# A change to a kernel

A Trainium2 kernel in raw Bass. Each change is traced through the code before it is run; then its result is given, and at the end why.

## The inputs

From the reference program:

~~~python
D_MODEL = 2048
BATCH = 1
SEQ = 256
DEPTH = 1
N_META = 16
GLA_HEADS = 4
GLA_KDIM = D_MODEL // 2
GLA_VDIM = D_MODEL
GLA_DK = GLA_KDIM // GLA_HEADS
GLA_DV = GLA_VDIM // GLA_HEADS
GLA_GATE_RANK = 16
GLA_GATE_TAU = 16.0
GLA_CHUNK = 64
MLA_HEADS = D_MODEL // 128
MLA_Q_LORA = D_MODEL // 4
MLA_KV_LORA = D_MODEL // 4
MLA_NOPE = 128
MLA_ROPE = 64
MLA_QK = MLA_NOPE + MLA_ROPE
MLA_V = 128
ROPE_THETA = 10000.0
Q_BLOCK = 128
FF_HIDDEN = -(-(8 * D_MODEL) // (3 * 256)) * 256
EPS = 1e-6
IN_SPLITS = (GLA_KDIM, GLA_KDIM, GLA_VDIM, GLA_VDIM, GLA_GATE_RANK,
             MLA_Q_LORA, MLA_KV_LORA, MLA_ROPE, D_MODEL, D_MODEL)
N_IN = sum(IN_SPLITS)
kernel_name = "hybrid_gla_mla_gated_block"
_drawn_inputs = setup_inputs
def setup_inputs(seed: int = 0) -> dict:
    key = jax.random.key(seed)
    ks = jax.random.split(key, 20)
    f32 = jnp.float32
    def nrm(k, shape, fan_in):
        return jax.random.normal(k, shape, f32) * (fan_in ** -0.5)
    def gain(k, shape):
        return 1.0 + 0.02 * jax.random.normal(k, shape, f32)
    return {
        "x": jax.random.normal(ks[0], (BATCH, SEQ, D_MODEL), f32),
        "meta_tokens": jax.random.normal(ks[1], (N_META, D_MODEL), f32),
        "norm1_g": gain(ks[2], (DEPTH, D_MODEL)),
        "w_in": nrm(ks[3], (DEPTH, D_MODEL, N_IN), D_MODEL),
        "gla_gate_w2": nrm(ks[4], (DEPTH, GLA_GATE_RANK, GLA_KDIM), GLA_GATE_RANK),
        "gla_gate_b": 0.1 * jax.random.normal(ks[5], (DEPTH, GLA_KDIM), f32),
        "gla_onorm_g": gain(ks[6], (DEPTH, GLA_DV)),
        "w_branch_a": nrm(ks[7], (DEPTH, GLA_VDIM, D_MODEL), GLA_VDIM),
        "q_a_norm_g": gain(ks[8], (DEPTH, MLA_Q_LORA)),
        "w_uq": nrm(ks[9], (DEPTH, MLA_Q_LORA, MLA_HEADS * MLA_QK), MLA_Q_LORA),
        "kv_a_norm_g": gain(ks[10], (DEPTH, MLA_KV_LORA)),
        "w_ukv": nrm(ks[11], (DEPTH, MLA_KV_LORA, MLA_HEADS * (MLA_NOPE + MLA_V)), MLA_KV_LORA),
        "q_norm_g": gain(ks[12], (DEPTH, MLA_QK)),
        "k_norm_g": gain(ks[13], (DEPTH, MLA_QK)),
        "w_branch_b": nrm(ks[14], (DEPTH, MLA_HEADS * MLA_V, D_MODEL), MLA_HEADS * MLA_V),
        "w_out": nrm(ks[15], (DEPTH, D_MODEL, D_MODEL), D_MODEL),
        "norm2_g": gain(ks[16], (DEPTH, D_MODEL)),
        "w_gate_up": nrm(ks[17], (DEPTH, D_MODEL, 2 * FF_HIDDEN), D_MODEL),
        "w_down": nrm(ks[18], (DEPTH, FF_HIDDEN, D_MODEL), FF_HIDDEN),
    }
def setup_inputs(seed=0):
    import zlib
    import numpy as np
    out = dict(_drawn_inputs(seed))
    spreads = {}
    factors = {'norm1_g': 3.769,
     'gla_gate_b': 3.622,
     'gla_onorm_g': 7.954,
     'q_a_norm_g': 8.0,
     'kv_a_norm_g': 8.0,
     'q_norm_g': 8.0,
     'k_norm_g': 8.0,
     'norm2_g': 13.071}
    for name, (base, spread) in spreads.items():
        noise = np.random.default_rng([zlib.crc32(name.encode()), seed]).standard_normal(out[name].shape)
        drawn = base * np.exp(spread * noise) if base else spread * noise
        out[name] = __import__('jax').numpy.asarray(drawn.astype(out[name].dtype))
    for name, factor in factors.items():
        out[name] = (out[name] * factor).astype(out[name].dtype)
    return out
~~~

## The kernel

This version passes the check below. Parts that the changes do not touch are left out, as marked.

~~~python
from contextlib import ExitStack
import numpy as np
import concourse.bass as bass
from concourse import mybir
F32 = mybir.dt.float32
F32R = mybir.dt.float32r
I32 = mybir.dt.int32
ACT = mybir.ActivationFunctionType
ALU = mybir.AluOpType
P = 128
D = 2048
META = 16
SEQ = 256
L = META + SEQ
KT = D // P
EPS = 1e-6
GLA_HEADS, DK, DV, RANK, TAU, CHUNK = 4, 256, 512, 16, 16.0, 64
HEADS, LORA, NOPE, ROPE, DVM = 16, 512, 128, 64, 128
QK = NOPE + ROPE
LT = LORA // P
FF = 5632
FT = FF // P
NEG = -1e30
LN_EXP = "natural_log_exp_and_others"
C_Q, C_K, C_V, C_R = 0, 1024, 2048, 4096
C_LR = 6144
C_CQ = C_LR + RANK
C_CKV = C_CQ + LORA
C_KR = C_CKV + LORA
C_ZA = C_KR + ROPE
C_ZB = C_ZA + D
PANEL = 2048
RAW, SPL = 4, 2
PAIRS = HEADS // 2
P_LAT = 1
P_MLA, N_MLA = P_LAT + 8, 4
P_GLA, N_GLA = P_MLA + N_MLA * PAIRS, 12
P_MRG, N_MRG = P_GLA + N_GLA * GLA_HEADS, 12
P_OUT, N_OUT = P_MRG + N_MRG * 4, 4
P_FF, N_FF = P_OUT + N_OUT * 4, 4
P_DN, N_DN = P_FF + N_FF * (FF // 256), 4
PANELS = P_DN + N_DN * (FT // 4)
G_1, G_2, G_O, G_QA, G_KVA, G_QN, G_QR, G_KN, G_KR, G_B, G_ALL = 0, 16, 32, 36, 40, 44, 45, 46, 47, 48, 56
TOK = ((0, META), (META, META + P), (META + P, L))
def wait(eng, sem, value):
    if isinstance(value, int) and value <= 0:
        return
    eng.wait_ge(sem, value)
class Chain:
    def __init__(self, eng, sem):
        self.eng, self.sem, self.total, self.base, self.k = eng, sem, 0, 0, 0
    def link(self, ins):
        self.k += 1
        ins.then_inc(self.sem, 1)
        self.eng.wait_ge(self.sem, self.base + self.k)
    def enter(self, turn, per):
        self.close()
        self.base, self.per = turn * per + self.total, per
    def leave(self, turns):
        assert self.k == self.per, (self.k, self.per)
        self.total += turns * self.per
        self.base, self.k = self.total, 0
    def close(self):
        self.total += self.k
        self.base, self.k = self.total, 0
def build(nc, x, meta, w_in, w2, w_a, w_uq, w_ukv, w_b, w_out, w_gu, w_dn, gains, consts, out):
    ctx = ExitStack()
    with ctx:
        def sem(name):
            return ctx.enter_context(nc.semaphore(name))
        BASE = 16512
        top = [0]
        def put(name, shape, dt=F32, at=None):
            size = -(-4 * int(np.prod(shape[1:])) // 32) * 32
            if at is None:
                at = top[0]
                top[0] += size
            return nc.alloc_sbuf_tensor_at(name, list(shape), dt, offset=BASE + at)
# ... lines 79 to 81 left out
        ident = put("ident", [P, P])
# ... lines 83 to 92 left out
        inchunk = put("inchunk", [P, P], I32)
# ... lines 94 to 151 left out
        top[0] = work
        o_gla = put("o_gla", [P, KT, SEQ])
        gx = put("gx", [P, 2, L])
        gl = put("gl", [P, 2, L])
        gb = put("gb", [P, 2, L])
        eb = put("eb", [P, 2, L])
        enb = put("enb", [P, 2, L])
        vT = gx
        kf = gl
        qd = put("qd", [P, 2, SEQ])
        ke = put("ke", [P, 2, L])
        kd = put("kd", [P, 2, L])
        kdn0 = put("kdn0", [P, DK])
        kdn = put("kdn", [P, 3, DK])
        va0 = put("va0", [P, DV])
        va = put("va", [P, 2, DV])
        am = put("am", [P, 2, P])
        st = put("st", [P, 4, 2, DV])
        osq = put("osq", [P, 4, SEQ])
        sr = put("sr", [P, 4, SEQ])
        ro = enb[:, 0, 0:SEQ]
        end_gla = top[0]
        o_lo_m = put("o_lo_m", [P, KT, SEQ], F32R, at=mixers)
        m_lo = put("m_lo", [P, KT, SEQ], F32R, at=mixers + 4 * KT * SEQ)
        o_lo_g = put("o_lo_g", [P, KT, SEQ], F32R, at=work)
        top[0] = work + 4 * KT * SEQ
        o_hi_m = put("o_hi_m", [P, KT, SEQ], F32R)
# ... lines 179 to 195 left out
        for name, end in (("mla", end_mla), ("lat", end_lat), ("x", end_x), ("gla", end_gla), ("mrg", end_mrg), ("ff", end_ff)):
# ... lines 197 to 203 left out
        psum = ctx.enter_context(nc.psum_tensor("psum", [P, 8, 512], F32))
        def pair(b, n):
            return psum[:, b:b + 2, 0:n]
        raw_in = [sem(f"raw_in{s}") for s in range(RAW)]
# ... lines 208 to 212 left out
        def after(p0, per, i, j):
            return i * (2 * per) + 2 * (p0 + j + 1)
        def raw_value(p0, per, i, j):
            p = p0 + j
            return i * (16 * per // RAW) + 16 * (p // RAW + 1)
        def slot(p0, j, n):
            return (p0 + j) % n
        UQ_PARTS = ((0, NOPE, 0), (NOPE, QK, LT * 2 * NOPE))
        def uq_part(t, a, b, at, from_raw):
            if from_raw:
                return t[:, 0:LT * 2 * QK].rearrange("p (k h c) -> p k h c", k=LT, h=2)[:, :, :, a:b]
            return t[:, at:at + LT * 2 * (b - a)].rearrange("p (k h c) -> p k h c", k=LT, h=2)
        S = {}
        def s(name):
            if name not in S:
                S[name] = sem(name)
            return S[name]
        FREE = {"pe": ("norm_sums", "o_added", "p_turned"),
                "act": ("sr_out", "o_out", "ro_done"),
                "dve": ("x2_out0", "x2_out1", "af_done", "gated", "merged", "a_lo_done")}
        def free_at_start(eng, owner):
            for name in FREE[owner]:
                eng.sem_inc(s(name), 1)
        @block.sync
        def _(sp):
            def load(p0, per, i, j, dst, src):
                if p0 + j >= RAW:
                    sp.wait_ge(lo_done, after(p0, per, i, j) - 2 * RAW)
                sp.dma_start(dst, src).then_inc(raw_in[slot(p0, j, RAW)], 16)
            def wide(p0, per, i, j, w, row0, col0):
                dst = raw[slot(p0, j, RAW)][:, :].rearrange("p (k c) -> p k c", k=8)
                src = w[row0:row0 + 8 * P, :].rearrange("(k p) c -> p k c", p=P)[:, :, bass.ds(col0, 256)]
                load(p0, per, i, j, dst, src)
            sp.dma_start(ident[:, :], consts["ident"]).then_inc(s("ident_in"), 16)
            sp.dma_start(xm[:, :], meta).then_inc(s("xm_in"), 16)
            xv = x.rearrange("o (t p) d -> p (o t) d", p=P)
# ... lines 249 to 255 left out
            def latent(j):
                wide(P_LAT, 8, 0, j, w_in, (j % 2) * 8 * P, (C_CKV, C_CQ)[j // 4] + 256 * (j // 2 % 2))
# ... lines 258 to 266 left out
            def load_uq(i, j, col):
                load(P_MLA, N_MLA, i, j, raw[slot(P_MLA, j, RAW)][:, 0:LT * 2 * QK].rearrange("p (k c) -> p k c", k=LT),
                     uq[:, :, bass.ds(col, 2 * QK)])
            def load_ukv(i, j, col):
                load(P_MLA, N_MLA, i, j, raw[slot(P_MLA, j, RAW)][:, :].rearrange("p (k c) -> p k c", k=LT),
                     ukv[:, :, bass.ds(col, 512)])
# ... lines 273 to 282 left out
            with sp.Fori(0, GLA_HEADS) as i:
                for j, col in enumerate((C_K, C_Q)):
                    for kh in range(2):
                        wide(P_GLA, N_GLA, i, 2 * j + kh, w_in, kh * 8 * P, i * DK + col)
                    if j == 0:
                        sp.wait_ge(s("kr_dup"), 1)
                        sp.dma_start(w2h[:, :], w2[:, bass.ds(i * DK, DK)]).then_inc(s("w2_in"), 16)
                for b in range(2):
                    for kh in range(2):
# ... lines 292 to 325 left out
        def _(pool):
            own = Chain(pool, pool_own)
            def mult(o, a):
                return nc.gpsimd.tensor_tensor(o, a, a, ALU.mult)
# ... lines 330 to 364 left out
            own.leave(4)
            nc.gpsimd.tensor_tensor(ssum[:, 0, :], ssum[:, 0, :], ssum[:, 1, :], ALU.add).then_inc(s("x2_sum"), 1)
            pool.wait_ge(s("r2_done"), 1)
            with pool.Fori(0, FF // 256) as i:
# ... lines 369 to 371 left out
        def _(act):
            own = Chain(act, act_own)
            free_at_start(act, "act")
            A = nc.scalar.activation
            def split(p0, per, i, j, n=PANEL, uq=False):
# ... lines 377 to 380 left out
                for half in range(2):
                    if p0 + j >= SPL:
                        act.wait_ge(used, after(p0, per, i, j) - 2 * SPL - 1 + half)
                    if uq:
                        part = UQ_PARTS[half]
                        A(uq_part(hi, *part, False), uq_part(src, *part, True), ACT.Copy).then_inc(hi_done, 1)
                    else:
                        cols = slice(half * n // 2, (half + 1) * n // 2)
                        A(hi[:, cols], src[:, cols], ACT.Copy).then_inc(hi_done, 1)
            def panel_over(p0, per, i, j, uq=False):
                split(p0, per, i, j + SPL, uq=uq)
                act.wait_ge(used, after(p0, per, i, j))
            def rstd(o, sums, n):
                own.link(A(o, sums, ACT.Ln, bias=EPS, scale=1.0 / n))
                return A(o, o, ACT.Exp, scale=-0.5)
# ... lines 396 to 411 left out
            def latent_norm(side):
                lo, n = (META, SEQ) if side else (0, L)
                act.wait_ge(s("lat_sums"), side + 1)
                rstd(rlat[:, side, lo:L], psum[:, 6 + side, 0:n], LORA).then_inc(s("rlat_done"), 1)
                act.wait_ge(s("lat_done"), side + 1)
                A((cq_hi if side else ckv_hi)[:, :, :], lat[:, side, :, lo:L], ACT.Copy).then_inc(s("lat_hi"), 1)
            for b in range(4):
                side, lo, n = (0, 0, L) if b < 2 else (1, META, SEQ)
                for kh in range(2):
                    panel_over(P_LAT, 8, 0, 2 * b + kh, uq=b == 3 and kh == 1)
                    if b == 2 and kh == 0:
                        latent_norm(0)
                A(lat[:, side, 2 * (b % 2):2 * (b % 2) + 2, lo:L], pair(2 * (b % 2), n), ACT.Copy).then_inc(s("lat_out"), 1)
            latent_norm(1)
            def pt_out(i):
                act.wait_ge(s("p_turned"), i + 1)
                wait(act, s("pv_done"), i - 1)
                A(pt0[:, :, :], psum[0:META, 6:8, 0:SEQ], ACT.Copy)
                A(pt1[:, :, :], psum[:, 6:8, SEQ:2 * SEQ], ACT.Copy)
                A(pt2[:, :, :], psum[:, 4, 0:2 * P].rearrange("p (h q) -> p h q", h=2), ACT.Copy).then_inc(s("pt_out"), 1)
            def om_out(i):
                act.wait_ge(s("pv_done"), i)
                dst = o_mla[:, bass.ds(i * 2 - 2, 2), :]
                A(dst, psum[:, 7, :].rearrange("p (h q) -> p h q", h=2), ACT.Copy).then_inc(s("om_out"), 1)
            def mla_turn(i, first, last):
                def queries_out():
                    A(qn[:, :, :], psum[:, 0, :].rearrange("p (h q) -> p h q", h=2), ACT.Copy).then_inc(s("qn_out"), 1)
                def rope_out():
                    A(qr[:, :], psum[:, 1, 0:SEQ], ACT.Copy).then_inc(s("qr_out"), 1)
                def rope_gain():
                    A(qrg[:, :], psum[:, 1, 0:SEQ], ACT.Copy, scale=gain[:, G_QR:G_QR + 1]).then_inc(s("qrg_out"), 1)
                def values_out():
                    A(vm0[:, :, :], psum[0:META, 1, SEQ:2 * SEQ].rearrange("p (h d) -> p h d", h=2), ACT.Copy)
                    A(vm[:, :, :, :].rearrange("p t h d -> p (t h d)"), psum[:, 5, :], ACT.Copy).then_inc(s("vm_out"), 1)
                panel_over(P_MLA, N_MLA, i, 0)
                if first:
                    act.wait_ge(s("lat_lo"), 2)
                    values_out()
                    A(kn[:, :, :], pair(2, L), ACT.Copy).then_inc(s("kn_out"), 1)
                    panel_over(P_MLA, N_MLA, i, 1)
                    queries_out()
                    rope_out()
                    rope_gain()
                else:
# ... lines 456 to 458 left out
                    rope_out()
                    A(kn[:, :, :], pair(2, L), ACT.Copy).then_inc(s("kn_out"), 1)
                    rope_gain()
                    om_out(i)
# ... lines 463 to 489 left out
            def gla_turn(i, first):
                own.enter(0 if first else i - 1, 2)
                panel_over(P_GLA, N_GLA, i, 0)
                if first:
                    pt_out(PAIRS)
                act.wait_ge(s("logits"), i + 1)
                for dt in range(2):
                    bias = gain[:, bass.ds(i * 2 + (G_B + dt), 1)]
                    A(gx[:, dt, :], psum[:, 2 + dt, 0:L], ACT.Identity, bias=bias)
                    last = A(gl[:, dt, :], psum[:, 2 + dt, 0:L], ACT.Abs, bias=bias)
                last.then_inc(s("logits_out"), 1)
                act.wait_ge(s("logits_out"), i + 1)
                own.link(A(gl[:, :, :], gl[:, :, :], ACT.Exp, scale=-1.0))
                A(gl[:, :, :], gl[:, :, :], ACT.Ln, bias=1.0).then_inc(s("gl_done"), 1)
                panel_over(P_GLA, N_GLA, i, 1)
                if first:
                    om_out(PAIRS)
                act.wait_ge(s("decay"), i + 1)
                A(eb[:, :, :], gb[:, :, :], ACT.Exp, scale=1.0 / TAU)
                A(enb[:, :, :], gb[:, :, :], ACT.Exp, scale=-1.0 / TAU)
                kr3 = kf[:, :, 0:META + 3 * CHUNK]
                A(kr3, kr3, ACT.Exp, scale=1.0 / TAU).then_inc(s("decay_exp"), 1)
                for j in (2, 3, 4, 5):
                    panel_over(P_GLA, N_GLA, i, j)
                A(vT[:, :, :], pair(0, L), ACT.Copy).then_inc(s("vT_out"), 1)
                act.wait_ge(s("kd_turned"), i + 1)
                if first:
                    act.wait_ge(s("zeros_set"), 1)
                A(kdn[0:CHUNK, 0, :], psum[0:CHUNK, 6, 0:DK], ACT.Copy)
                A(kdn[CHUNK:P, 1, :], psum[CHUNK:P, 6, 0:DK], ACT.Copy)
                A(kdn0[0:META, :], psum[0:META, 6, DK:2 * DK], ACT.Copy)
                A(kdn[0:CHUNK, 2, :], psum[0:CHUNK, 7, 0:DK], ACT.Copy).then_inc(s("kdn_out"), 1)
                def v_out(b):
                    act.wait_ge(s("v_turned"), i * 2 + (b + 1))
                    act.wait_ge(s("o_added"), i + 1)
                    c = slice(256 * b, 256 * b + 256)
                    A(va[:, :, c], psum[:, 4 + b, :].rearrange("p (t d) -> p t d", t=2), ACT.Copy)
                    A(va0[0:META, c], psum[0:META, 7, DK:2 * DK], ACT.Copy).then_inc(s("v_out"), 1)
                panel_over(P_GLA, N_GLA, i, 6)
                v_out(0)
                panel_over(P_GLA, N_GLA, i, 7)
                A(vT[:, :, :], pair(2, L), ACT.Copy).then_inc(s("vT_out"), 1)
                panel_over(P_GLA, N_GLA, i, 8)
                v_out(1)
                panel_over(P_GLA, N_GLA, i, 9)
                act.wait_ge(s("gated"), i + 1)
                A(sr[:, 0:2, :], pair(0, SEQ), ACT.Silu).then_inc(s("sr_out"), 1)
                panel_over(P_GLA, N_GLA, i, 10)
                act.wait_ge(s("o_added"), i + 2)
                o = psum[:, 6:8, :].rearrange("p b (v q) -> p (b v) q", q=SEQ)
                A(osq[:, :, :], o, ACT.Square).then_inc(s("o_sq"), 1)
                A(o_gla[:, bass.ds(i * 4, 4), :], o, ACT.Copy).then_inc(s("o_out"), 1)
                panel_over(P_GLA, N_GLA, i, 11)
                A(sr[:, 2:4, :], pair(2, SEQ), ACT.Silu).then_inc(s("sr_out"), 1)
                act.preload_act_table_set(LN_EXP)
                act.wait_ge(s("o_sums"), i + 1)
                own.link(A(ro, psum[:, 4, 0:SEQ], ACT.Ln, bias=EPS, scale=1.0 / DV))
                A(ro, ro, ACT.Exp, scale=-0.5).then_inc(s("ro_done"), 1)
# ... lines 548 to 551 left out
            own.leave(GLA_HEADS - 1)
            def o_his(dst, src):
                for q in range(4):
                    A(dst[:, 4 * q:4 * q + 4, :], src[:, 4 * q:4 * q + 4, :], ACT.Copy).then_inc(s("o_hi"), 1)
            def merge_turn(i, first):
                for b in range(2):
# ... lines 558 to 564 left out
                    act.wait_ge(s("merged"), blk + 1)
                    A(sa[:, :, :], pair(0, SEQ), ACT.Sigmoid).then_inc(s("sa_done"), 1)
                    A(sb[:, :, :], zb[:, bass.ds(i * 4 + 2 * b, 2), :], ACT.Sigmoid).then_inc(s("sb_done"), 1)
                    for j in range(2, 6):
# ... lines 569 to 615 left out
        def _(dve):
            own = Chain(dve, dve_own)
            V = nc.vector
            free_at_start(dve, "dve")
            def split(p0, per, i, j, n=PANEL, uq=False):
                k = slot(p0, j, SPL)
                lo, hi, src = wlo[k], whi[k], raw[slot(p0, j, RAW)]
                for half in range(2):
                    dve.wait_ge(hi_done, after(p0, per, i, j) - 1 + half)
                    if uq:
                        part = UQ_PARTS[half]
                        V.tensor_tensor(uq_part(lo, *part, False), uq_part(src, *part, True),
                                        uq_part(hi, *part, False).bitcast(F32), ALU.subtract).then_inc(lo_done, 1)
                    else:
                        cols = slice(half * n // 2, (half + 1) * n // 2)
                        V.tensor_tensor(lo[:, cols], src[:, cols], hi[:, cols].bitcast(F32), ALU.subtract).then_inc(lo_done, 1)
            def panel_over(p0, per, i, j, uq=False):
                split(p0, per, i, j + SPL, uq=uq)
                dve.wait_ge(used, after(p0, per, i, j))
# ... lines 635 to 655 left out
            for h in range(2):
                V.tensor_tensor(krsq[:, h, :], kr[:, :], kr[:, :], ALU.mult).then_inc(s("kr_sq"), 1)
            V.tensor_scalar(krg[:, :], kr[:, :], gain[0:ROPE, G_KR:G_KR + 1], None, ALU.mult).then_inc(s("krg_done"), 1)
            def latent_norm(side):
                lo = META if side else 0
                dve.wait_ge(s("rlat_done"), side + 1)
                g0 = G_QA if side else G_KVA
                for k in range(LT):
                    last = V.scalar_tensor_tensor(lat[:, side, k, lo:L], lat[:, side, k, lo:L],
                                                  gain[:, g0 + k:g0 + k + 1], rlat[:, side, lo:L], ALU.mult, ALU.mult)
                last.then_inc(s("lat_done"), 1)
                dve.wait_ge(s("lat_hi"), side + 1)
                hi, lw = (cq_hi, cq_lo) if side else (ckv_hi, ckv_lo)
                V.tensor_tensor(lw[:, :, :], lat[:, side, :, lo:L], hi[:, :, :].bitcast(F32),
                                ALU.subtract).then_inc(s("lat_lo"), 1)
            for b in range(4):
# ... lines 672 to 676 left out
                if b == 0:
# ... lines 678 to 681 left out
                    own.link(V.tensor_tensor(krn[:, :], sin2[:, :], psum[:, 5, 0:L], ALU.mult))
                    V.tensor_tensor(krr[:, :], krc[:, :], krn[:, :], ALU.add).then_inc(s("krr_done"), 1)
                dve.wait_ge(s("lat_out"), b + 1)
                t = slice(2 * (b % 2), 2 * (b % 2) + 2)
# ... lines 686 to 688 left out
            def half(h):
                return slice(ROPE * h, ROPE * h + ROPE)
            def mla_turn(i, last_one):
# ... lines 692 to 719 left out
                own.link(last)
                V.tensor_scalar(nb[:, :], mx[:, :], -(QK ** -0.5), None, ALU.mult).then_inc(s("nb_done"), 1)
                dve.wait_ge(s("p_exp"), 2 * i + 2)
                own.link(V.reciprocal(rs[:, :], sm[:, :]))
# ... lines 724 to 729 left out
            with dve.Fori(0, PAIRS - 1) as i:
                own.enter(i, 4)
                mla_turn(i, False)
            own.leave(PAIRS - 1)
            own.enter(0, 4)
            mla_turn(PAIRS - 1, True)
            own.leave(1)
            dve.wait_ge(s("const_keep"), 16)
            def gla_turn(i, first):
                own.enter(0 if first else i - 1, 6)
                panel_over(P_GLA, N_GLA, i, 0)
                dve.wait_ge(s("gl_done"), i + 1)
                own.link(V.scalar_tensor_tensor(gx[:, :, :], gx[:, :, :], 0.0, gl[:, :, :], ALU.min, ALU.subtract))
                for dt in range(2):
                    last = V.tensor_tensor_scan(gb[:, dt, :], keep[:, :], gx[:, dt, :], 0.0, ALU.mult, ALU.add)
                own.link(last)
                for dt in range(2):
                    V.tensor_tensor(kf[:, dt, 0:META], gb[:, dt, META - 1:META].broadcast_to([P, META]),
                                    gb[:, dt, 0:META], ALU.subtract)
                    g3 = gb[:, dt, META:META + 3 * CHUNK].rearrange("p (c t) -> p c t", t=CHUNK)
                    last = V.tensor_tensor(kf[:, dt, META:META + 3 * CHUNK].rearrange("p (c t) -> p c t", t=CHUNK),
                                           g3[:, :, CHUNK - 1:CHUNK].broadcast_to([P, 3, CHUNK]), g3, ALU.subtract)
                last.then_inc(s("decay"), 1)
                panel_over(P_GLA, N_GLA, i, 1)
                if first:
                    dve.wait_ge(s("om_out"), PAIRS)
                    V.memset(am[:, :, :], 0.0)
                    V.memset(va0[:, :], 0.0)
                    V.memset(kdn0[:, :], 0.0)
                    V.memset(kdn[:, :, :], 0.0).then_inc(s("zeros_set"), 1)
                dve.wait_ge(s("decay_exp"), i + 1)
                V.tensor_tensor(ke[:, :, :], enb[:, :, :], pair(0, L), ALU.mult)
                n = META + 3 * CHUNK
                V.tensor_tensor(kd[:, :, 0:n], kf[:, :, 0:n], pair(0, n), ALU.mult).then_inc(s("kd_done"), 1)
                panel_over(P_GLA, N_GLA, i, 2)
                panel_over(P_GLA, N_GLA, i, 3)
                V.scalar_tensor_tensor(qd[:, :, :], pair(2, SEQ), DK ** -0.5, eb[:, :, META:L], ALU.mult,
                                       ALU.mult).then_inc(s("qd_done"), 1)
                panel_over(P_GLA, N_GLA, i, 4)
                panel_over(P_GLA, N_GLA, i, 5)
                dve.wait_ge(s("a_in"), i + 1)
                dve.wait_ge(s("zeros_set"), 1)
                dve.wait_ge(s("const_inchunk"), 16)
                V.memset(tick[:, :], 0.0)
                for c in range(2):
                    last = V.copy_predicated(am[:, c, :], inchunk[:, :], psum[:, 5, c * P:(c + 1) * P])
                last.then_inc(s("am_done"), 1)
                panel_over(P_GLA, N_GLA, i, 6)
                panel_over(P_GLA, N_GLA, i, 7)
                panel_over(P_GLA, N_GLA, i, 8)
                panel_over(P_GLA, N_GLA, i, 9)
                for c in range(4):
                    for dt in range(2):
                        n = 2 * c + dt
                        dve.wait_ge(s("ds_in"), i * 8 + (n + 1))
                        src = psum[:, (6, 7, 4, 5)[n % 4], :]
                        if c == 0:
                            ins = V.tensor_copy(st[:, 0, dt, :], src)
                        else:
                            end = META + c * CHUNK - 1
                            ins = V.scalar_tensor_tensor(st[:, c, dt, :], st[:, c - 1, dt, :], eb[:, dt, end:end + 1], src,
                                                         ALU.mult, ALU.add)
                        ins.then_inc(s("st_done"), 1)
                        dve.wait_ge(s("st_done"), i * 8 + (n + 1))
                panel_over(P_GLA, N_GLA, i, 10)
                panel_over(P_GLA, N_GLA, i, 11)
                dve.wait_ge(s("ro_done"), i + 2)
                for v in range(4):
                    ov = o_gla[:, bass.ds(i * 4 + v, 1), :].rearrange("p a q -> p (a q)")
                    own.link(V.scalar_tensor_tensor(ov, ov, gain[:, G_O + v:G_O + v + 1], ro, ALU.mult, ALU.mult))
                dve.wait_ge(s("sr_out"), i * 2 + 3)
                og = o_gla[:, bass.ds(i * 4, 4), :]
                V.tensor_tensor(og, og, sr[:, :, :], ALU.mult).then_inc(s("gated"), 1)
# ... lines 803 to 806 left out
            own.leave(GLA_HEADS - 1)
            def o_los(n, dst, src, hi):
                for q in range(4):
                    t = slice(4 * q, 4 * q + 4)
                    dve.wait_ge(s("o_hi"), 4 * n + q + 1)
                    V.tensor_tensor(dst[:, t, :], src[:, t, :], hi[:, t, :].bitcast(F32), ALU.subtract).then_inc(s("o_lo"), 1)
            def merge_turn(i, first):
                own.enter(0 if first else i - 1, 4)
                for b in range(2):
# ... lines 816 to 825 left out
                    own.link(V.tensor_tensor(mb[:, :, :], sb[:, :, :], pair(4, SEQ), ALU.mult))
                    V.tensor_tensor(mf[:, :, :], mf[:, :, :], mb[:, :, :], ALU.add).then_inc(s("mf_done"), 1)
                    dve.wait_ge(s("m_hi_done"), blk + 1)
                    t = bass.ds(i * 4 + 2 * b, 2)
# ... lines 830 to 835 left out
            with dve.Fori(0, 4) as i:
                for b in range(2):
                    for kh in range(2):
                        panel_over(P_OUT, N_OUT, i, 2 * b + kh)
                    V.tensor_copy(x2[:, bass.ds(i * 4 + 2 * b, 2), :], pair(2 * b, SEQ)).then_inc(s(f"x2_out{b}"), 1)
                    dve.wait_ge(s("h2_hi_done"), i * 2 + (b + 1))
                    for m in range(2):
# ... lines 843 to 847 left out
            def ff_turn(i, first):
# ... lines 849 to 852 left out
                dve.wait_ge(s("af_done"), i + 1)
                V.tensor_tensor(sg[:, :, :], r2[:, :, :], pair(0, SEQ), ALU.mult).then_inc(s("gate_out"), 1)
                for j in range(2, 4):
                    panel_over(P_FF, N_FF, i, j)
                dve.wait_ge(s("sgr_done"), i + 1)
                dve.wait_ge(s("a_lo_done"), i + 1)
                V.tensor_tensor(af[:, :, :], sg[:, :, :], pair(2, SEQ), ALU.mult).then_inc(s("af_done"), 1)
                dve.wait_ge(s("a_hi_done"), i + 1)
                t = bass.ds(i * 2, 2)
# ... lines 862 to 869 left out
            for c in range(4):
# ... lines 871 to 875 left out
                V.tensor_tensor(yT[:, c % 2], x2[:, 4 * c:4 * c + 4, :],
                                psum[:, 2 * c:2 * c + 2, :].rearrange("p b (v q) -> p (b v) q", q=SEQ), ALU.add).then_inc(s("y_done"), 1)
        @block.tensor
        def _(pe):
            M = nc.tensor.matmul
            free_at_start(pe, "pe")
            def three(o, a, b, start, stop, skip=False):
                M(o, a[0], b[0], start=start, stop=False, skip_group_check=skip)
                M(o, a[0], b[1], start=False, stop=False, skip_group_check=skip)
                return M(o, a[1], b[0], start=False, stop=stop, skip_group_check=skip)
            def panel(p0, per, i, j):
                pe.wait_ge(lo_done, after(p0, per, i, j) - 1)
                k = slot(p0, j, SPL)
                return whi[k], wlo[k]
            def second_half(p0, per, i, j, last=None):
                if last is not None:
                    last.then_inc(used, 1)
                pe.wait_ge(lo_done, after(p0, per, i, j))
            def wide(p0, per, i, j, kh, b0, src, lo=META, start=True):
                banks = b0 if isinstance(b0, tuple) else (b0, b0 + 1)
                hi_lo = [w[:, :].rearrange("p (k c) -> p k c", k=8) for w in panel(p0, per, i, j)]
                n = L - lo if src is h_pair else SEQ
                for k in range(8):
                    kk = 8 * kh + k
                    rhs = [t[:, kk, lo:L] if src is h_pair else t[:, kk, :] for t in src]
                    for m in range(2):
                        lhs = [w[:, k, m * P:(m + 1) * P] for w in hi_lo]
                        last = three(psum[:, banks[m], 0:n], lhs, rhs, start and kh == 0 and k == 0, kh == 1 and k == 7)
                    if k == 3:
                        second_half(p0, per, i, j, last)
                last.then_inc(used, 1)
# ... lines 907 to 909 left out
            def x_sum(f):
                if f < 12:
                    pe.wait_ge(s("x_sq2"), f // 4 + 1)
                else:
                    pe.wait_ge(s("x_sq"), f + 1)
                return M(psum[:, 4, 0:L], ones[:, :], xsq[:, f, :], start=f == 0, stop=f == KT - 1)
# ... lines 916 to 942 left out
            def lat_sum(side):
                lo = 0 if side == 0 else META
                pe.wait_ge(s("lat_sq"), 2 * side + 2)
                for k in range(LT):
                    last = M(psum[:, 6 + side, 0:L - lo], ones[:, :], latsq[:, side, k, lo:L], start=k == 0, stop=k == LT - 1)
                last.then_inc(s("lat_sums"), 1)
# ... lines 949 to 960 left out
            def mla_norms(i):
                pe.wait_ge(s("mla_sq"), i + 1)
                pe.wait_ge(s("vm_out"), i + 1)
                pe.wait_ge(s("qrg_out"), i + 1)
                for h in range(2):
                    M(psum[:, 4, h * SEQ:(h + 1) * SEQ], ones[:, :], qnsq[:, h, :], start=True, stop=True)
                    M(psum[:, 1 + 4 * h, 0:L], ones[:, :], knsq[:, h, :], start=True, stop=True)
                M(psum[:, 7, 0:SEQ], rot2[:, :], qrg[:, :], start=True, stop=True).then_inc(s("norm_sums"), 1)
            def mla_scores(i):
                pe.wait_ge(s("qk_done"), i + 1)
                for h in range(2):
                    for t, (c0, n) in enumerate(((0, META + P), (META + P, L))):
                        o = psum[:, 4 + h, c0:c0 + n]
                        q = slice(t * P, (t + 1) * P)
                        M(o, qs[:, h, q], ks[:, h, 0:n], start=True, stop=False)
                        last = M(o, qrs[:, q], krs[:, h, 0:n], start=False, stop=True)
                last.then_inc(s("scores"), 1)
            def mla_turn_p(i):
                T = nc.tensor.transpose
                pe.wait_ge(s("p_done"), i)
                for h in range(2):
                    for t, sc in enumerate((sc0, sc1)):
                        q = slice(t * P, (t + 1) * P)
                        T(psum[0:META, 6 + h, q], sc[:, h, 0:META], ident[:, :])
                        T(psum[:, 6 + h, SEQ + t * P:SEQ + (t + 1) * P], sc[:, h, META:META + P], ident[:, :])
                    last = T(psum[:, 4, h * P:(h + 1) * P], sc1[:, h, META + P:L], ident[:, :])
                last.then_inc(s("p_turned"), 1)
            def mla_pv(i):
                pe.wait_ge(s("pt_out"), i)
                for h in range(2):
                    o = psum[:, 7, h * SEQ:(h + 1) * SEQ]
                    M(o, vm0[:, h, :], pt0[:, h, :], start=True, stop=False)
                    M(o, vm[:, 0, h, :], pt1[:, h, :], start=False, stop=False)
                    last = M(o[:, P:SEQ], vm[:, 1, h, :], pt2[:, h, :], start=False, stop=True)
                last.then_inc(s("pv_done"), 1)
# ... lines 996 to 1011 left out
            def mla_keys(w_ukv):
                for h in range(2):
                    for k in range(LT):
                        last = three(psum[:, 2 + h, 0:L], [w[:, k, h, 0:NOPE] for w in w_ukv],
                                     [ckv_hi[:, k, :], ckv_lo[:, k, :]], k == 0, k == LT - 1)
                return last
            def mla_values(w_ukv, t):
                a, b = TOK[t]
                o = psum[0:META, 1, SEQ:2 * SEQ] if t == 0 else psum[:, 5, (t - 1) * SEQ:t * SEQ]
                o = o.rearrange("p (h d) -> p h d", h=2)
                for k in range(LT):
                    last = three(o, [ckv_hi[:, k, a:b], ckv_lo[:, k, a:b]], [w[:, k, :, NOPE:] for w in w_ukv],
                                 k == 0, k == LT - 1)
                return last
# ... lines 1026 to 1062 left out
            def turn_values(i, b):
                pe.wait_ge(s("vT_out"), i * 2 + (b + 1))
                if b == 0:
                    pe.wait_ge(s("kdn_out"), i + 1)
                else:
                    pe.wait_ge(s("v_out"), i * 2 + 1)
                T = nc.tensor.transpose
                for m in range(2):
                    T(psum[0:META, 7, DK + m * P:DK + (m + 1) * P], vT[:, m, 0:META], ident[:, :])
                    for t in range(2):
                        last = T(psum[:, 4 + b, t * 256 + m * P:t * 256 + (m + 1) * P], vT[:, m, TOK[t + 1][0]:TOK[t + 1][1]],
                                 ident[:, :])
                last.then_inc(s("v_turned"), 1)
            def gla_turn(i, first):
                G = (P_GLA, N_GLA, i)
# ... lines 1078 to 1091 left out
                wide(*G, 3, 1, 2, h_pair)
                pe.wait_ge(s("kd_done"), i + 1)
                pe.wait_ge(s("ro_done"), i + 1)
                wide(*G, 4, 0, 0, h_pair, 0)
                wide(*G, 5, 1, 0, h_pair, 0)
                T = nc.tensor.transpose
                if first:
                    pe.wait_ge(s("om_out"), PAIRS)
                pe.wait_ge(s("o_out"), i + 1)
                for dt in range(2):
                    d = slice(dt * P, (dt + 1) * P)
                    T(psum[:, 6, d], kd[:, dt, META:META + P], ident[:, :])
                    T(psum[0:META, 6, DK + dt * P:DK + (dt + 1) * P], kd[:, dt, 0:META], ident[:, :])
                    last = T(psum[0:CHUNK, 7, d], kd[:, dt, META + P:META + P + CHUNK], ident[:, :])
                last.then_inc(s("kd_turned"), 1)
                pe.wait_ge(s("qd_done"), i + 1)
                for c in range(2):
                    for dt in range(2):
                        last = M(psum[:, 5, c * P:(c + 1) * P], ke[:, dt, META + c * P:META + (c + 1) * P],
                                 qd[:, dt, c * P:(c + 1) * P], start=dt == 0, stop=dt == 1)
                last.then_inc(s("a_in"), 1)
                wide(*G, 6, 0, 2, h_pair, 0)
                turn_values(i, 0)
                wide(*G, 7, 1, 2, h_pair, 0)
                wide(*G, 8, 0, 0, h_pair)
                pe.wait_ge(s("am_done"), i + 1)
                turn_values(i, 1)
                wide(*G, 9, 1, 0, h_pair)
                pe.wait_ge(s("v_out"), i * 2 + 2)
                for c in range(4):
                    for dt in range(2):
                        n = 2 * c + dt
                        d = slice(dt * P, (dt + 1) * P)
                        if n >= 4:
                            pe.wait_ge(s("st_done"), i * 8 + (n - 3))
                        o = psum[:, (6, 7, 4, 5)[n % 4], :]
                        if c == 0:
                            last = M(o, kdn0[:, d], va0[:, :], start=True, stop=True)
                        else:
                            last = M(o, kdn[:, c - 1, d], va[:, (c - 1) // 2, :], start=True, stop=True)
                        last.then_inc(s("ds_in"), 1)
                wide(*G, 10, 0, 2, h_pair)
                pe.wait_ge(s("st_done"), i * 8 + 8)
                for v in range(4):
                    vs = slice(v * P, (v + 1) * P)
                    for c in range(2):
                        col = (v % 2) * SEQ + c * P
                        o = psum[:, 6 + v // 2, col:col + P]
                        M(o, va[:, c, vs], am[:, c, :], start=True, stop=False)
                        for r in range(2):
                            q = 2 * c + r
                            for dt in range(2):
                                last = M(o[:, r * CHUNK:(r + 1) * CHUNK], st[:, q, dt, vs],
                                         qd[:, dt, q * CHUNK:(q + 1) * CHUNK], start=False, stop=dt == 1 and r == 1)
                last.then_inc(s("o_added"), 1)
                wide(*G, 11, 1, 2, h_pair)
                pe.wait_ge(s("o_sq_sum"), i + 1)
                M(psum[:, 4, 0:SEQ], ones[:, :], osq[:, 0, :], start=True, stop=True).then_inc(s("o_sums"), 1)
            pe.wait_ge(s("zb_out"), PAIRS)
            gla_turn(0, True)
            with pe.Fori(1, GLA_HEADS) as i:
                gla_turn(i, False)
            pe.wait_ge(s("sr_out"), 2 * GLA_HEADS)
            def merge_turn(i, first):
                for b in range(2):
                    G = (P_MRG, N_MRG, i)
# ... lines 1158 to 1225 left out
            def down(i, c, first, last_one):
                hi_lo = [w[:, :].rearrange("p (k c) -> p k c", k=4) for w in panel(P_DN, N_DN, i, c)]
                for k in range(4):
                    if k == 2:
                        second_half(P_DN, N_DN, i, c, last)
                    rhs = [t[:, bass.ds(i * 4 + k, 1), :].rearrange("p a q -> p (a q)") for t in (a_hi, a_lo)]
                    for m in range(4):
                        o = psum[:, 2 * c + m // 2, (m % 2) * SEQ:(m % 2 + 1) * SEQ]
                        last = three(o, [w[:, k, m * P:(m + 1) * P] for w in hi_lo], rhs,
                                     first and k == 0 and m % 2 == 0, last_one and k == 3, skip=True)
                last.then_inc(used, 1)
# ... lines 1237 to 1247 left out
            def turn(c):
                pe.wait_ge(s("y_done"), c + 1)
                for t in range(2):
                    for m in range(4):
                        last = nc.tensor.transpose(psum[:, 2 * c + t, m * P:(m + 1) * P], yT[:, c % 2, m, t * P:(t + 1) * P],
                                                   ident[:, :])
                last.then_inc(s("y_turned"), 1)
# ... lines 1255 to 1259 left out
def tables():
# ... lines 1261 to 1270 left out
    ang = np.tile(np.arange(L, dtype=f32)[None, :] * inv[:, None], (4, 1))
# ... lines 1272 to 1274 left out
    return {
        "ident": np.eye(P, dtype=f32),
        "rot2": np.kron(np.eye(2, dtype=f32), swap),
        "dup": np.stack([np.tile(eye, (1, 2)), np.tile(swap, (1, 2))], 1),
# ... lines 1279 to 1284 left out
def kernel(x, meta_tokens, norm1_g, w_in, gla_gate_w2, gla_gate_b, gla_onorm_g, w_branch_a, q_a_norm_g, w_uq,
# ... lines 1286 to 1288 left out
    def columns(g):
        return np.asarray(g).reshape(-1, P).T
# ... lines 1291 to 1303 left out
    ap = {n: nc.dram_tensor(n, a.shape, mybir.dt.from_np(a.dtype), kind="ExternalInput").ap() for n, a in arrays.items()}
    out = nc.dram_tensor("out", (1, SEQ, D), F32, kind="ExternalOutput").ap()
    def two_d(n):
        a = ap[f"in_{n}"]
        return a.rearrange("o k c -> (o k) c")
# ... lines 1309 to 1314 left out
~~~

## The check

Each version is built for the chip and then run in the instruction-level simulator with its race detector on. The run must end, and the outputs must be finite and agree with the reference within bounds. A version can fail by a data race, a semaphore race, a deadlock, NaN or inf, wrong values, a read of memory that it has not written, or a refusal by the build. The simulator fills memory that was never written with NaN and refuses most reads of bytes that still belong to an earlier tile.

## Change 1, to the kernel above

~~~diff
--- before.py
+++ after.py
@@ -158,15 +158,18 @@
         enb = put("enb", [P, 2, L])
         vT = gx
         kf = gl
+        ebp = put("ebp", [P, 2, 1])
         qd = put("qd", [P, 2, SEQ])
+        qx = put("qx", [P, 2, SEQ])
+        kx = put("kx", [P, 2, CHUNK])
         ke = put("ke", [P, 2, L])
         kd = put("kd", [P, 2, L])
         kdn0 = put("kdn0", [P, DK])
-        kdn = put("kdn", [P, 3, DK])
+        kdn = put("kdn", [P, DK])
         va0 = put("va0", [P, DV])
         va = put("va", [P, 2, DV])
         am = put("am", [P, 2, P])
-        st = put("st", [P, 4, 2, DV])
+        st = put("st", [P, 2, 2, DV])
         osq = put("osq", [P, 4, SEQ])
         sr = put("sr", [P, 4, SEQ])
         ro = enb[:, 0, 0:SEQ]
@@ -515,10 +518,8 @@
                 act.wait_ge(s("kd_turned"), i + 1)
                 if first:
                     act.wait_ge(s("zeros_set"), 1)
-                A(kdn[0:CHUNK, 0, :], psum[0:CHUNK, 6, 0:DK], ACT.Copy)
-                A(kdn[CHUNK:P, 1, :], psum[CHUNK:P, 6, 0:DK], ACT.Copy)
-                A(kdn0[0:META, :], psum[0:META, 6, DK:2 * DK], ACT.Copy)
-                A(kdn[0:CHUNK, 2, :], psum[0:CHUNK, 7, 0:DK], ACT.Copy).then_inc(s("kdn_out"), 1)
+                A(kdn[:, :], psum[:, 6, 0:DK], ACT.Copy)
+                A(kdn0[0:META, :], psum[0:META, 6, DK:2 * DK], ACT.Copy).then_inc(s("kdn_out"), 1)
                 def v_out(b):
                     act.wait_ge(s("v_turned"), i * 2 + (b + 1))
                     act.wait_ge(s("o_added"), i + 1)
@@ -736,7 +737,7 @@
             own.leave(1)
             dve.wait_ge(s("const_keep"), 16)
             def gla_turn(i, first):
-                own.enter(0 if first else i - 1, 6)
+                own.enter(0 if first else i - 1, 8)
                 panel_over(P_GLA, N_GLA, i, 0)
                 dve.wait_ge(s("gl_done"), i + 1)
                 own.link(V.scalar_tensor_tensor(gx[:, :, :], gx[:, :, :], 0.0, gl[:, :, :], ALU.min, ALU.subtract))
@@ -755,16 +756,30 @@
                     dve.wait_ge(s("om_out"), PAIRS)
                     V.memset(am[:, :, :], 0.0)
                     V.memset(va0[:, :], 0.0)
-                    V.memset(kdn0[:, :], 0.0)
-                    V.memset(kdn[:, :, :], 0.0).then_inc(s("zeros_set"), 1)
+                    V.memset(kdn0[:, :], 0.0).then_inc(s("zeros_set"), 1)
                 dve.wait_ge(s("decay_exp"), i + 1)
                 V.tensor_tensor(ke[:, :, :], enb[:, :, :], pair(0, L), ALU.mult)
                 n = META + 3 * CHUNK
-                V.tensor_tensor(kd[:, :, 0:n], kf[:, :, 0:n], pair(0, n), ALU.mult).then_inc(s("kd_done"), 1)
+                own.link(V.tensor_tensor(kd[:, :, 0:n], kf[:, :, 0:n], pair(0, n), ALU.mult))
+                c0 = slice(META, META + CHUNK)
+                e0, e1 = META + CHUNK - 1, META + 2 * CHUNK - 1
+                V.tensor_tensor(ebp[:, :, :], eb[:, :, e0:e0 + 1], eb[:, :, e1:e1 + 1], ALU.mult)
+                own.link(V.tensor_copy(kx[:, :, :], kd[:, :, c0]))
+                for dt in range(2):
+                    last = V.tensor_scalar(kd[:, dt, c0], kd[:, dt, c0], eb[:, dt, e1:e1 + 1], None, ALU.mult)
+                last.then_inc(s("kd_done"), 1)
                 panel_over(P_GLA, N_GLA, i, 2)
                 panel_over(P_GLA, N_GLA, i, 3)
                 V.scalar_tensor_tensor(qd[:, :, :], pair(2, SEQ), DK ** -0.5, eb[:, :, META:L], ALU.mult,
                                        ALU.mult).then_inc(s("qd_done"), 1)
+                dve.wait_ge(s("qd_done"), i + 1)
+                q4 = [t[:, :, :].rearrange("p d (c t) -> p d c t", t=CHUNK) for t in (qx, qd)]
+                for dt in range(2):
+                    V.tensor_copy(q4[0][:, dt, 0:4:2, :], q4[1][:, dt, 0:4:2, :])
+                    for c in (1, 3):
+                        e = META + c * CHUNK - 1
+                        last = V.tensor_scalar(q4[0][:, dt, c, :], q4[1][:, dt, c, :], eb[:, dt, e:e + 1], None, ALU.mult)
+                last.then_inc(s("qx_done"), 1)
                 panel_over(P_GLA, N_GLA, i, 4)
                 panel_over(P_GLA, N_GLA, i, 5)
                 dve.wait_ge(s("a_in"), i + 1)
@@ -772,25 +787,23 @@
                 dve.wait_ge(s("const_inchunk"), 16)
                 V.memset(tick[:, :], 0.0)
                 for c in range(2):
-                    last = V.copy_predicated(am[:, c, :], inchunk[:, :], psum[:, 5, c * P:(c + 1) * P])
-                last.then_inc(s("am_done"), 1)
+                    V.copy_predicated(am[:, c, :], inchunk[:, :], psum[:, 5, c * P:(c + 1) * P])
+                V.tensor_copy(am[0:CHUNK, :, CHUNK:P],
+                              psum[0:CHUNK, 5, 2 * P:3 * P].rearrange("p (c t) -> p c t", c=2)).then_inc(s("am_done"), 1)
                 panel_over(P_GLA, N_GLA, i, 6)
                 panel_over(P_GLA, N_GLA, i, 7)
                 panel_over(P_GLA, N_GLA, i, 8)
                 panel_over(P_GLA, N_GLA, i, 9)
-                for c in range(4):
-                    for dt in range(2):
-                        n = 2 * c + dt
-                        dve.wait_ge(s("ds_in"), i * 8 + (n + 1))
-                        src = psum[:, (6, 7, 4, 5)[n % 4], :]
-                        if c == 0:
-                            ins = V.tensor_copy(st[:, 0, dt, :], src)
-                        else:
-                            end = META + c * CHUNK - 1
-                            ins = V.scalar_tensor_tensor(st[:, c, dt, :], st[:, c - 1, dt, :], eb[:, dt, end:end + 1], src,
-                                                         ALU.mult, ALU.add)
-                        ins.then_inc(s("st_done"), 1)
-                        dve.wait_ge(s("st_done"), i * 8 + (n + 1))
+                for n in range(4):
+                    c, dt = n // 2, n % 2
+                    dve.wait_ge(s("ds_in"), i * 4 + (n + 1))
+                    src = psum[:, (6, 7, 4, 5)[n], :]
+                    if c == 0:
+                        V.tensor_copy(st[:, 0, dt, :], src).then_inc(s("st_done"), 1)
+                    else:
+                        dve.wait_ge(s("st_done"), i * 4 + (dt + 1))
+                        V.scalar_tensor_tensor(st[:, 1, dt, :], st[:, 0, dt, :], ebp[:, dt, :], src,
+                                               ALU.mult, ALU.add).then_inc(s("st_done"), 1)
                 panel_over(P_GLA, N_GLA, i, 10)
                 panel_over(P_GLA, N_GLA, i, 11)
                 dve.wait_ge(s("ro_done"), i + 2)
@@ -1101,14 +1114,18 @@
                 for dt in range(2):
                     d = slice(dt * P, (dt + 1) * P)
                     T(psum[:, 6, d], kd[:, dt, META:META + P], ident[:, :])
-                    T(psum[0:META, 6, DK + dt * P:DK + (dt + 1) * P], kd[:, dt, 0:META], ident[:, :])
-                    last = T(psum[0:CHUNK, 7, d], kd[:, dt, META + P:META + P + CHUNK], ident[:, :])
+                    last = T(psum[0:META, 6, DK + dt * P:DK + (dt + 1) * P], kd[:, dt, 0:META], ident[:, :])
                 last.then_inc(s("kd_turned"), 1)
                 pe.wait_ge(s("qd_done"), i + 1)
                 for c in range(2):
                     for dt in range(2):
                         last = M(psum[:, 5, c * P:(c + 1) * P], ke[:, dt, META + c * P:META + (c + 1) * P],
                                  qd[:, dt, c * P:(c + 1) * P], start=dt == 0, stop=dt == 1)
+                for c in range(2):
+                    for dt in range(2):
+                        k0 = kx[:, dt, :] if c == 0 else kd[:, dt, META + P:META + P + CHUNK]
+                        last = M(psum[0:CHUNK, 5, 2 * P + c * CHUNK:2 * P + (c + 1) * CHUNK], k0,
+                                 qd[:, dt, c * P + CHUNK:(c + 1) * P], start=dt == 0, stop=dt == 1)
                 last.then_inc(s("a_in"), 1)
                 wide(*G, 6, 0, 2, h_pair, 0)
                 turn_values(i, 0)
@@ -1118,31 +1135,22 @@
                 turn_values(i, 1)
                 wide(*G, 9, 1, 0, h_pair)
                 pe.wait_ge(s("v_out"), i * 2 + 2)
-                for c in range(4):
-                    for dt in range(2):
-                        n = 2 * c + dt
-                        d = slice(dt * P, (dt + 1) * P)
-                        if n >= 4:
-                            pe.wait_ge(s("st_done"), i * 8 + (n - 3))
-                        o = psum[:, (6, 7, 4, 5)[n % 4], :]
-                        if c == 0:
-                            last = M(o, kdn0[:, d], va0[:, :], start=True, stop=True)
-                        else:
-                            last = M(o, kdn[:, c - 1, d], va[:, (c - 1) // 2, :], start=True, stop=True)
-                        last.then_inc(s("ds_in"), 1)
+                for n in range(4):
+                    dt = n % 2
+                    d = slice(dt * P, (dt + 1) * P)
+                    k, v = (kdn0, va0[:, :]) if n < 2 else (kdn, va[:, 0, :])
+                    M(psum[:, (6, 7, 4, 5)[n], :], k[:, d], v, start=True, stop=True).then_inc(s("ds_in"), 1)
                 wide(*G, 10, 0, 2, h_pair)
-                pe.wait_ge(s("st_done"), i * 8 + 8)
+                pe.wait_ge(s("qx_done"), i + 1)
+                pe.wait_ge(s("st_done"), i * 4 + 4)
                 for v in range(4):
                     vs = slice(v * P, (v + 1) * P)
                     for c in range(2):
                         col = (v % 2) * SEQ + c * P
                         o = psum[:, 6 + v // 2, col:col + P]
                         M(o, va[:, c, vs], am[:, c, :], start=True, stop=False)
-                        for r in range(2):
-                            q = 2 * c + r
-                            for dt in range(2):
-                                last = M(o[:, r * CHUNK:(r + 1) * CHUNK], st[:, q, dt, vs],
-                                         qd[:, dt, q * CHUNK:(q + 1) * CHUNK], start=False, stop=dt == 1 and r == 1)
+                        for dt in range(2):
+                            last = M(o, st[:, c, dt, vs], qx[:, dt, c * P:(c + 1) * P], start=False, stop=dt == 1)
                 last.then_inc(s("o_added"), 1)
                 wide(*G, 11, 1, 2, h_pair)
                 pe.wait_ge(s("o_sq_sum"), i + 1)
~~~

### Trace

1. The diff in order.
 - Layout: `ebp`, `qx`, `kx` added; `kdn` becomes [P, 256]; `st` goes from four states to two.
 - ACT: `kdn` is one full copy of bank 6, and the bank 7 copy goes.
 - DVE: `own.enter` takes 8; the `kdn` memset goes; `kd` is linked, `ebp` and `kx` are made, and `kd` chunk 0 is rescaled. `qx` is built and raises `qx_done`. `am` gets a copy from bank 5 columns 256:384. The state loop has four trips.
 - PE: the bank 7 transpose goes; four 64x64 score matmuls are added in bank 5; there are four state matmuls; the output uses `st[:, c]` with `qx`.

2. Space, in bytes per partition. Removed: 2048 (`kdn`) + 8192 (`st`). Added: 32 + 2048 + 512. `end_gla` falls by 7648, so there is no space problem.

3. Does the new placement hit live MLA data? The buffers before `ebp` (`gx` to `enb`) keep their addresses. Everything after is written later. On DVE in the first turn, `dve.wait_ge(s("om_out"), PAIRS)` precedes the memsets, `ebp`, `kx` and `qx`. ACT passes `om_out(PAIRS)` itself before its `eb` and `kdn` writes. Closed by those waits.

4. Does the new placement hit merge buffers? `o_hi_m` starts where `gx` starts and spans 16384 bytes, as before. It covers `enb`, hence `ro`, which DVE reads until `gated`; its ordering is needed with or without the shift. `sr` moves from offset 49024 to 41376 past `gx`. The merge buffers beyond `o_hi_m` and the first merge lines are left out, so this part cannot be settled from the printed lines.

5. Chain count. Links in the turn: `gx` 1, scan 2, `kd` 3, `kx` copy 4, four `ov` links 8. `leave` asserts `k == per`, 8 == 8. Turn 1 has the same 8. This agrees.

6. Algebra of the state. `st[0]` is the META state. The old recurrence gives S2 = (S0·e0 + K0)·e1 + K1, with e0 at column 79 and e1 at column 143. New: `ebp` = e0·e1; `kd` columns 16:80 are multiplied by `eb` column 143; columns 80:144 stay. `kdn` with `va[:, 0, :]` then gives K0·e1 + K1. This equals S2.

7. Algebra of the output. Chunks 0 and 2 use `qd` unchanged. Chunk 1 uses e = 16+64-1 = 79 and chunk 3 uses e = 16+192-1 = 207, the ends of chunks 0 and 2. For keys of chunk 2c and queries of chunk 2c+1, the score needs the key decayed to its chunk end: `kx` for c = 0 (saved before the rescale) and `kd` columns 144:208 for c = 1. `qd` slices are 64:128 and 192:256. The result goes to `am[0:CHUNK, c, CHUNK:P]`, keys on partitions, queries on columns. The DK scale sits in `qd`. All terms of the old four-state form are there once, given that `inchunk` masks to one chunk; `tables` is partly left out, but the old use of the mask requires that.

8. Can DVE read `kd` stale? The `kd` multiply is under `own.link`. The `kx` copy is linked before the in-place rescale, so neither its read of `kd` nor its completion is open. `ebp` is issued before the linked copy and read far later; an increment on a later instruction of this strict FIFO stands for an earlier one here, as in the passing scan pair, and the state loop adds further waits. `qx` reads `qd` after `dve.wait_ge(s("qd_done"), i + 1)`. Closed.

9. Who orders PE reads? `kx` and `kd` are behind `kd_done`; `qd` is behind `qd_done`; `qx` is behind `qx_done` at i+1. For reuse, DVE rewrites `kx` after `panel_over(..., 1)` of the next turn and `qx` after panel 3. Each waits on `used` from PE matmuls later than the old reads, and the Trainium skill's tensor engine page says matmuls complete in program order. Closed.

10. State semaphores. In turn 0, `ds_in` gives 1..4 and `st_done` gives 1..4. For n=2 DVE waits `st_done` >= 1 and for n=3 >= 2, both already issued. PE waits 4. In turn 1 the targets are 5..8, PE 8; in turn 3, 13..16, PE 16. No cycle appears: PE issues all four matmuls without waiting for DVE.

11. Banks after the removed PE waits. The four state outputs use banks 6, 7, 4, 5 once each. Bank 6 was last read by ACT for `kdn`, closed by `kdn_out` in `turn_values(i, 0)`. Banks 7, 4 and 5 were read by `v_out`, closed by `pe.wait_ge(s("v_out"), i * 2 + 2)`. The output matmuls write 6 and 7 after `st_done` 4. `wide` for panel 10 uses banks 2 and 3. No collision.

12. Bank 5 scores. The old groups fill columns 0:256 and the new ones 256:384. Each group is two consecutive matmuls, start then accumulate, so a later start clears bits of finished groups only and their data stays. PE's next write to bank 5 is `turn_values(i, 1)`, after `am_done`, now on the last DVE reader. Closed.

13. Output group flags: `va`/`am` starts over all 128 columns, then two full-width accumulates, stop at dt 1. Shapes are [128,128] by [128,128]. They agree.

14. Unwritten bytes. `kdn` now has all 128 partitions written from a full transpose, so its memset is not needed. `kdn0` and `va0` keep theirs, and `zeros_set` is still raised once. `am` keeps its memset.

15. Legality. The `am` copy has one PSUM input [64, 2, 64] and starts at partition 0. `tensor_scalar` takes an fp32 [P, 1] SBUF scalar. `0:4:2` steps the free dimension. `ebp[:, dt, :]` is [P, 1]. These are within the engine rules.

16. Is the `am` overlap ordered? `copy_predicated` covers `am[:, c, :]` and the following `tensor_copy` writes part of it with no wait. Both are DVE writes; the copy reads PSUM, not `am`. The vector page says the next op does not start until the pipe empties, while its warning concerns read-after-write. Off-chunk elements are masked off, so the predicated copy does not change the copied block's bytes. PE gets `am_done` from the last one. If the predicated copy is counted as a reader of `am`, its earlier input still precedes the copy. The value is safe; how the detector treats this write pair is the residue.

17. Weighing: no certain fault on any schedule. Counts, banks and algebra agree. The riskiest new access is the `am` copy after the two predicated copies, closed by in-order DVE execution with `am_done` on the last write. The shifted `sr` against unprinted merge buffers is a lesser doubt. The forecast is a pass; a data race would be the likeliest failure.

Verdict before the run: it passes the check (chance of passing: 77 in 100).

### Result

The version failed with a data race.

~~~text
RaceCondition: Single-core race (core 0)
WRITE(am_134) without proper synchronization with prior op WRITE(am_134) which is DVE instruction #393, but this WRITE is only synchronized with DVE instructions through #381.
Prior Instruction I-2372 : DVE CopyPredicated out=[dt.float32@am_134_set:[[256, 128], [1, 128]]] in=[dt.int32@inchunk_67_set:[[128, 128], [1, 128]], dt.float32@psum_set+2560:[[4096, 128], [1, 128]]] 
Current Instruction I-2374 : DVE TensorCopy out=[dt.float32@am_134_set+64:[[256, 64], [128, 2], [1, 64]]] in=[dt.float32@psum_set+2816:[[4096, 64], [1, 128]]]  update:S[am_done]++1
~~~

## Trying a fix

Step 16 names this write pair. `CopyPredicated` #393 writes `am` for c = 0; I-2374 overwrites columns 64:128, with DVE waits reaching only #381. In-order issue is not completion. Linking the last predicated copy covers both; it makes nine links per turn, so `own.enter` must take 9.

~~~diff
--- before.py
+++ after.py
@@ -738,5 +738,5 @@
             dve.wait_ge(s("const_keep"), 16)
             def gla_turn(i, first):
-                own.enter(0 if first else i - 1, 8)
+                own.enter(0 if first else i - 1, 9)
                 panel_over(P_GLA, N_GLA, i, 0)
                 dve.wait_ge(s("gl_done"), i + 1)
@@ -788,5 +788,6 @@
                 V.memset(tick[:, :], 0.0)
                 for c in range(2):
-                    V.copy_predicated(am[:, c, :], inchunk[:, :], psum[:, 5, c * P:(c + 1) * P])
+                    last = V.copy_predicated(am[:, c, :], inchunk[:, :], psum[:, 5, c * P:(c + 1) * P])
+                own.link(last)
                 V.tensor_copy(am[0:CHUNK, :, CHUNK:P],
                               psum[0:CHUNK, 5, 2 * P:3 * P].rearrange("p (c t) -> p c t", c=2)).then_inc(s("am_done"), 1)
~~~

The link waits for the c = 1 predicated copy, and its increment also stands for the c = 0 copy before it, as in the scan pair. The block copy then starts after both writes. Links per turn are gx 1, scan 2, `kd` 3, `kx` 4, `am` 5 and four `ov` to 9, matching `per`. No tile moves. The remaining risk is a second race that this one hid, or the shifted `sr` against left-out merge lines; a pass is more likely. Chance of passing: 86 in 100.

The patched version passed the check.

The run confirms that the link and a count of nine clear the check, with no second race and values within bounds; it was not run on a chip. The patch cures the fault with a real completion wait and keeps the whole change.

## Why change 1 failed

The rule is that two overlapping DVE writes need a completion wait or an explicit drain between them, although one engine runs both. TensorE is not held to it in the same way: the passing kernel's `three` issues its accumulating matmuls into one PSUM region with no wait between them. It comes from the message, which asks for synchronization between two DVE writes. The race detector compares whole access patterns, so for it the elements that the mask skips still count as written.

In the passing kernel each block had one `copy_predicated` per turn. The earlier memset was behind `zeros_set`, and the next turn came after the self-waits on `st_done`.

Harm on a chip is unclear. The Trainium skill's vector engine page measures stale same-engine read-after-write and says that a next op which is not held starts earlier; neither is a measurement of this pair of writes.

The trace in hindsight. Step 16 reached the exact pair and noted rightly that "Both are DVE writes". From engine order and the mask it concluded "The value is safe", but neither is the completion wait that the check asks for. It cited the vector page on the next op waiting for the pipe to empty, but not the page's addition that a next op which is not held starts earlier.

It then left "how the detector treats this write pair" as a residue, and step 17 called the access "closed by in-order DVE execution".

The printed code showed the convention. `V.memset(am[:, :, :], 0.0)` is separated from `copy_predicated` by `dve.wait_ge(s("zeros_set"), 1)` on the same engine. The change itself links the `kx` copy before it rescales `kd` in place. The new pair on `am` has neither a link nor a self-wait.

The recounts in steps 2, 5 and 10 hold for the version as traced; the patched version raises step 5's count to nine. Step 17 did name this copy as the riskiest access and a data race as the likeliest failure.

To carry over. When a change adds a second DVE write over part of a buffer that DVE has just written, look for a completion wait or an explicit drain between the two. Masking and queue order do not replace it for this check, which compares whole access patterns.
